# A change to a kernel

A Trainium2 kernel in Tile for eight cores. Each change is traced through the code before it is run; then its result is given, and at the end why.

## The inputs

From the reference program:

~~~python
D_MODEL = 2048
BATCH = 1
SEQ = 256
DEPTH = 1
PLE_DIM = 256
D_FF = ((8 * D_MODEL // 3 + 255) // 256) * 256
MIX_WIDTH = D_MODEL
GDN_HEAD_DIM = 128
GDN_WIDTH = MIX_WIDTH // 2
GDN_HEADS = GDN_WIDTH // GDN_HEAD_DIM
SSM_HEAD_DIM = 64
SSM_WIDTH = MIX_WIDTH - GDN_WIDTH
SSM_HEADS = SSM_WIDTH // SSM_HEAD_DIM
SSM_GROUPS = 2
SSM_STATE = 128
CONV_K = 4
CHUNK = 64
EPS = 1e-6
GDN_QKV_DIM = 3 * GDN_WIDTH
SSM_XBC_DIM = SSM_WIDTH + 2 * SSM_GROUPS * SSM_STATE
IN_SIZES = (GDN_QKV_DIM, GDN_WIDTH, GDN_HEADS, GDN_HEADS, SSM_WIDTH, SSM_XBC_DIM, SSM_HEADS)
IN_DIM = sum(IN_SIZES)
IN_SPLITS = tuple(int(s) for s in np.cumsum(IN_SIZES)[:-1])
kernel_name = 'hybrid_gdn_ssd_macaron_block'
~~~

The reference program's inputs, by name, type and shape, before any split over the cores:

~~~text
x: bfloat16 [1, 256, 2048]
p: bfloat16 [1, 1, 256, 256]
ffn1_norm: bfloat16 [1, 2048]
ffn1_w_gate: bfloat16 [1, 2048, 5632]
ffn1_w_up: bfloat16 [1, 2048, 5632]
ffn1_w_down: bfloat16 [1, 5632, 2048]
mix_norm: bfloat16 [1, 2048]
w_in: bfloat16 [1, 2048, 6688]
gdn_conv_w: bfloat16 [1, 4, 3072]
gdn_a_log: bfloat16 [1, 8]
gdn_dt_bias: bfloat16 [1, 8]
gdn_out_norm: bfloat16 [1, 128]
ssm_conv_w: bfloat16 [1, 4, 1536]
ssm_conv_b: bfloat16 [1, 1536]
ssm_a_log: bfloat16 [1, 16]
ssm_dt_bias: bfloat16 [1, 16]
ssm_d: bfloat16 [1, 16]
ssm_out_norm: bfloat16 [1, 1024]
w_out: bfloat16 [1, 2048, 2048]
ffn2_norm: bfloat16 [1, 2048]
ffn2_w_gate: bfloat16 [1, 2048, 5632]
ffn2_w_up: bfloat16 [1, 2048, 5632]
ffn2_w_down: bfloat16 [1, 5632, 2048]
ple_norm: bfloat16 [1, 2048]
ple_w_gate: bfloat16 [1, 2048, 2048]
ple_w_proj: bfloat16 [1, 256, 2048]
ple_post_norm: bfloat16 [1, 2048]
final_norm: bfloat16 [2048]
~~~

## The kernel

This version passes the check below.

~~~python
import concourse.bass as bass
from concourse import mybir
C = ("core_a", "core_b", "hbm")
BF = mybir.dt.bfloat16
F32 = mybir.dt.float32
I32 = mybir.dt.int32
ALU = mybir.AluOpType
ACT = mybir.ActivationFunctionType
G = [list(range(8))]
EPS = 1e-6
def input_shard_spec():
    return {
        "ffn1_w_gate": (None, None, C),
        "ffn1_w_up": (None, None, C),
        "ffn1_w_down": (None, C, None),
        "ffn2_w_gate": (None, None, C),
        "ffn2_w_up": (None, None, C),
        "ffn2_w_down": (None, C, None),
        "ple_w_gate": (None, None, C),
        "ple_w_proj": (None, None, C),
        "gdn_a_log": (None, C),
        "gdn_dt_bias": (None, C),
        "ssm_a_log": (None, C),
        "ssm_dt_bias": (None, C),
        "ssm_d": (None, C),
        "ssm_out_norm": (None, C),
    }
def kernel(tc, ins, outs):
    nc = tc.nc
    pools = []
    def pool(name, bufs=1, psum=False):
        p = (tc.psum_pool if psum else tc.sbuf_pool)(name=name, bufs=bufs)
        pools.append(p)
        return p.__enter__()
    cst = pool("cst")
    wp = pool("wp")
    act = pool("act")
    wk = pool("wk", bufs=2)
    w1 = pool("w1", bufs=1)
    acc = pool("acc", bufs=3, psum=True)
    sma = pool("sma", bufs=3, psum=True)
    smb = pool("smb", bufs=2, psum=True)
    half = [0]
    tf = pool("tf", bufs=3)
    bg = pool("bg", bufs=4)
    def accp(shape=(128, 512), dt=F32):
        return acc.tile(list(shape), dt, name="accp")
    def smp(shape=(128, 512), dt=F32):
        return (sma, smb)[half[0]].tile(list(shape), dt, name=f"smp{half[0]}")
    mm = nc.tensor.matmul
    nc.scalar.preload_act_table_set("natural_log_exp_and_others")
    V = nc.vector
    S = nc.scalar
    P = nc.gpsimd
    bias = cst.tile([128, 4], F32, name="bias")
    for i, v in enumerate((1.0, EPS, 128.0 * EPS * EPS)):
        V.memset(bias[:, i:i + 1], v)
    one, eps, eps2 = (bias[:, i:i + 1] for i in range(3))
    def rsq(out, in_, alpha, beta=eps):
        S.activation(out, in_, ACT.Ln, scale=alpha, bias=beta)
        S.activation(out, out, ACT.Exp, scale=-0.5)
    def sigmoid(out, in_):
        n = out.shape[0]
        V.tensor_scalar(out=out, in0=in_, scalar1=-43.0, scalar2=None, op0=ALU.max)
        S.activation(out, out, ACT.Exp, scale=-1.0)
        S.activation(out, out, ACT.Ln, bias=one[0:n])
        S.activation(out, out, ACT.Exp, scale=-1.0)
    wca = cst.tile([128, 6, 256], BF, name="wca")
    def load_wca(i, n):
        src = ins[n][:] if n == "final_norm" else ins[n][0]
        nc.sync.dma_start(out=wca[:, i, :], in_=src.rearrange("(c f) -> c f", f=256).unsqueeze(1).to_broadcast([8, 16, 256]))
    load_wca(0, "ffn1_norm")
    wq, wdmas, consts = [], [], []
    def wload(out, in_):
        wq.append((out, in_))
    def issue(n, after=None):
        for _ in range(min(n, len(wq))):
            out, in_ = wq.pop(0)
            d = nc.sync.dma_start(out=out, in_=in_)
            for dep in [after] if after else [w.ins.name for w in wdmas[-3:-2]]:
                tc.add_manual_dep(d.ins, dep, mybir.DependencyInfo(mybir.DependencyClass.Sync, mybir.DependencyReason.DATA), reason="pace")
            after = None
            wdmas.append(d)
            if len(wdmas) > 3:
                for _ in range(2):
                    if consts:
                        consts.pop(0)()
    def load_gu(l):
        tiles = []
        g, u = ins[f"ffn{l}_w_gate"][0], ins[f"ffn{l}_w_up"][0]
        for j, o, n, kk in ((0, 0, 256, 8), (1, 256, 448, 4)):
            t = wp.tile([128, 16, 2 * n], BF, name=f"gu{j}")
            for s, src in ((0, g), (1, u)):
                for k in range(0, 16, kk):
                    wload(t[:, k:k + kk, s * n:(s + 1) * n],
                          src[k * 128:(k + kk) * 128, o:o + n].rearrange("(k p) f -> p k f", p=128))
            tiles.append(t)
        return tiles
    def load_down(l):
        t = wp.tile([128, 6, 2048], BF, name="wd")
        d = ins[f"ffn{l}_w_down"][0]
        for k in range(5):
            wload(t[:, k, :], d[k * 128:(k + 1) * 128, :])
        wload(t[0:64, 5, :], d[640:704, :])
        return t
    gu1 = load_gu(1)
    wd1 = load_down(1)
    issue(1)
    pid_s = nc.sync.partition_id()
    xo = act.tile([128, 2, 256], BF, name="xo")
    for h in range(2):
        nc.sync.dma_start(out=xo[:, h, :],
                          in_=ins["x"][0, bass.ds(pid_s * 16 + h * 128, 16), :].rearrange("a (c f) -> c a f", f=256))
    issue(2)
    rows2 = cst.tile([32, 128], BF, name="rows2")
    cb = cst.tile([1, 3, 128], BF, name="cb")
    sc = cst.tile([128, 8], BF, name="sc")
    p_in = act.tile([128, 2, 256], BF, name="p_in", tag="t_p")
    wpj = wk.tile([128, 2, 256], BF, name="wpj", tag="sg")
    gs = pid_s // 4
    hsl, gsl = bass.ds(pid_s * 128, 128), bass.ds(gs * 128, 128)
    scw = ins["ssm_conv_w"][0]
    D = nc.sync.dma_start
    consts += [
        lambda: D(out=p_in[:], in_=ins["p"][0, 0].rearrange("(h p) f -> p h f", p=128)),
        lambda: D(out=wpj[:], in_=ins["ple_w_proj"][0].rearrange("(k p) f -> p k f", p=128)),
        lambda: load_wca(4, "ple_post_norm"),
        lambda: load_wca(1, "mix_norm"),
        lambda: D(out=rows2[12:16, :], in_=scw[:, hsl]),
        lambda: D(out=rows2[24:25, :], in_=ins["ssm_out_norm"][:, :]),
        lambda: D(out=rows2[25:26, :], in_=ins["gdn_out_norm"][:, :]),
    ]
    for s_ in range(3):
        consts.append(lambda s_=s_: D(out=rows2[s_ * 4:s_ * 4 + 4, :], in_=ins["gdn_conv_w"][0][:, s_ * 1024:(s_ + 1) * 1024][:, hsl]))
    for s_ in range(2):
        consts.append(lambda s_=s_: D(out=rows2[16 + s_ * 4:20 + s_ * 4, :], in_=scw[:, 1024 + s_ * 256:1280 + s_ * 256][:, gsl]))
    for c0, n, w in ((0, "gdn_a_log", 1), (1, "ssm_a_log", 2), (3, "gdn_dt_bias", 1), (4, "ssm_dt_bias", 2), (6, "ssm_d", 2)):
        consts.append(lambda c0=c0, n=n, w=w: D(out=sc[:, c0:c0 + w], in_=ins[n][0:1, :].to_broadcast([128, w])))
    consts += [
        lambda: D(out=cb[0:1, 0, :], in_=ins["ssm_conv_b"][:, hsl]),
        lambda: D(out=cb[0:1, 1, :], in_=ins["ssm_conv_b"][:, 1024:1280][:, gsl]),
        lambda: D(out=cb[0:1, 2, :], in_=ins["ssm_conv_b"][:, 1280:1536][:, gsl]),
        lambda: load_wca(2, "ffn2_norm"),
        lambda: load_wca(3, "ple_norm"),
        lambda: load_wca(5, "final_norm"),
    ]
    win = wp.tile([128, 16, 1056], BF, name="win", tag="win")
    W = ins["w_in"][0]
    wcols = [(0, pid_s * 128), (1, pid_s * 128 + 1024), (2, pid_s * 128 + 2048), (3, pid_s * 128 + 5136),
             (4, gs * 128 + 6160), (5, gs * 128 + 6416), (7, pid_s * 128 + 4112), (6, pid_s * 128 + 3072)]
    wload(win[:, :, 1024:1040], W[:, 4096:4112].rearrange("(k p) f -> p k f", p=128))
    wload(win[:, :, 1040:1056], W[:, 6672:6688].rearrange("(k p) f -> p k f", p=128))
    for i, o in wcols:
        for k in (0, 8):
            wload(win[:, k:k + 8, i * 128:(i + 1) * 128],
                  W[k * 128:(k + 8) * 128, bass.ds(o, 128)].rearrange("(k p) f -> p k f", p=128))
    wo = wp.tile([128, 2, 2048], BF, name="wo")
    for i in range(2):
        wload(wo[:, i, :], ins["w_out"][0][bass.ds(pid_s * 128 + i * 1024, 128), :])
    gu2 = load_gu(2)
    wd2 = load_down(2)
    wpl = wp.tile([128, 16, 256], BF, name="wpl", tag="win")
    for k in (0, 8):
        wload(wpl[:, k:k + 8, :], ins["ple_w_gate"][0][k * 128:(k + 8) * 128, :].rearrange("(k p) f -> p k f", p=128))
    identf = cst.tile([128, 128], F32, name="identf")
    V.memset(identf[:], 1.0)
    P.affine_select(out=identf[:], in_=identf[:], pattern=[[-1, 128]], compare_op=ALU.is_equal, fill=0.0, base=0, channel_multiplier=1)
    e16 = cst.tile([128, 16], F32, name="e16")
    V.tensor_reduce(out=e16[:], in_=identf[:].rearrange("p (r a) -> p a r", a=16), axis=mybir.AxisListType.X, op=ALU.add)
    e16f = cst.tile([128, 8, 16], F32, name="e16f")
    V.tensor_copy(e16f[:], e16[:].unsqueeze(1).to_broadcast([128, 8, 16]))
    ident = cst.tile([128, 128], BF, name="ident")
    V.tensor_copy(ident[:], identf[:])
    sel = cst.tile([128, 8, 8, 16], BF, name="sel")
    def late_constants1():
        V.memset(rows2[:], 0.0)
        V.memset(sel[:], 0.0)
        V.memset(ones[:], 1.0)
        V.memset(onesf[:], 1.0)
        V.memset(msk[:], 1.0)
        V.memset(cin[:, :, 0:3], 0.0)
        V.memset(bia4[:], 0.0)
        for c in range(8):
            V.tensor_copy(sel[:, c, c, :], e16[:])
        V.memset(um[:], 1.0)
        P.affine_select(out=um[:], in_=um[:], pattern=[[1, 128]], compare_op=ALU.is_ge, fill=0.0, base=0, channel_multiplier=-1)
        V.tensor_scalar(out=mneg[:, 0, :], in0=um[:], scalar1=-1.0, scalar2=1e30, op0=ALU.add, op1=ALU.mult)
        V.tensor_scalar(out=mneg[:, 1, :], in0=um[:], scalar1=1e30, scalar2=None, op0=ALU.mult)
        for i, n in ((0, 16), (1, 32), (2, 64)):
            nb = 128 // n
            P.affine_select(out=msk[:, i, :], in_=msk[:, i, :], pattern=[[-n, nb], [0, n]], compare_op=ALU.is_ge, fill=0.0, base=0, channel_multiplier=1)
            P.affine_select(out=msk[:, i, :], in_=msk[:, i, :], pattern=[[n, nb], [0, n]], compare_op=ALU.is_ge, fill=0.0, base=n - 1, channel_multiplier=-1)
        for i in (3, 2, 1):
            V.tensor_sub(msk[:, i, :], msk[:, i, :], msk[:, i - 1, :])
    def late_constants2():
        for j, o in ((0, pid_v), (1, pid_v * 2 + 16), (2, pid_v * 2 + 17)):
            V.tensor_copy(selm[:, j:j + 1], identf[0:32, bass.ds(o, 1)])
        V.tensor_scalar(out=selm[:, 3:4], in0=identf[0:32, bass.ds(pid_v + 8, 1)], scalar1=-1.0, scalar2=None, op0=ALU.mult)
        ps = smp((128, 32), BF)
        nc.tensor.transpose(ps[:], rows2[:], ident[0:32, 0:32])
        V.tensor_copy(pc[:], ps[:])
        for i in range(24):
            V.tensor_scalar(out=dg[:, i, :], in0=ident[:], scalar1=pc[:, i:i + 1], scalar2=None, op0=ALU.mult)
        V.tensor_copy(scf[:], sc[:])
        V.tensor_copy(bia4[:, 0:3], sc[:, 3:6])
        S.activation(nega[:], scf[:, 0:3], ACT.Exp)
        V.tensor_scalar(out=nega[:], in0=nega[:], scalar1=-1.0, scalar2=None, op0=ALU.mult)
        for r in range(2):
            V.tensor_copy(dsk[r * 64:(r + 1) * 64, :], scf[r * 64:(r + 1) * 64, 6 + r:7 + r])
    ones = cst.tile([128, 128], BF, name="ones")
    onesf = cst.tile([1, 128], F32, name="onesf")
    um = cst.tile([128, 128], F32, name="um")
    mneg = cst.tile([128, 2, 128], F32, name="mneg")
    msk = cst.tile([128, 4, 128], BF, name="msk")
    selm = cst.tile([32, 4], F32, name="selm")
    pc = cst.tile([128, 32], F32, name="pc")
    dg = cst.tile([128, 24, 128], BF, name="dg")
    scf = cst.tile([128, 8], F32, name="scf")
    bia4 = cst.tile([128, 4], F32, name="bia4")
    nega = cst.tile([128, 3], F32, name="nega")
    dsk = cst.tile([128, 1], F32, name="dsk")
    cin = cst.tile([128, 6, 259], BF, name="cin")
    def bcast(out, in_, stream, **pat):
        with tc.collective(replica_groups=G, shared_outs=[out], sems=1, stream=stream) as cc:
            cc.remote_dma_broadcast_einops(out, in_, remote_sem=cc.sems[0], **pat)
            cc.wait_inc(cc.sems[0], 16, acquire=[out])
    def val(g):
        while True:
            try:
                next(g)
            except StopIteration as e:
                return e.value
    def sumsq(h_ap, n=1):
        ss = wk.tile([128, n], F32, name=f"ss{n}")
        for i in range(n):
            junk = wk.tile([128, 256], BF, name="junk")
            S.activation(junk[:], h_ap if n == 1 else h_ap[:, i, :], ACT.Square, accum_out=ss[:, i:i + 1])
        yield
        pt = smp((128, n))
        mm(pt[:], e16f[:].rearrange("p r a -> p (r a)"), ss[:], start=True, stop=True)
        rstd = wk.tile([128, n], F32, name=f"rstd{n}")
        rsq(rstd[:], pt[:], 1.0 / 2048)
        return rstd
    def norm_ag(hc, ni, h, dst):
        rstd = val(sumsq(hc))
        y = wk.tile([128, 256], BF, name="y")
        V.scalar_tensor_tensor(out=y[:], in0=hc, scalar=rstd[:], in1=wca[:, ni, :], op0=ALU.mult, op1=ALU.mult)
        yield
        half[0] = h
        pt = smp((128, 2, 128), BF)
        for hh in range(2):
            nc.tensor.transpose(pt[:, hh, :], y[:, hh * 128:(hh + 1) * 128], ident[:])
        own = wk.tile([128, 16, 16], BF, name="own")
        V.tensor_copy(own[:].rearrange("p (c hh) a -> p hh c a", hh=2), pt[:].rearrange("p hh (c a) -> p hh c a", a=16))
        bcast(dst[:, h], own[:], "AB"[h], repeat="R p k a -> S p R k a")
    def norm_ag2(hc, ni, dst):
        rstd = val(sumsq(hc, 2))
        own = wk.tile([128, 2, 16, 16], BF, name="own2", tag="dec")
        for h in range(2):
            y = wk.tile([128, 256], BF, name="y")
            V.scalar_tensor_tensor(out=y[:], in0=hc[:, h, :], scalar=rstd[:, h:h + 1], in1=wca[:, ni, :], op0=ALU.mult, op1=ALU.mult)
            pt = smp((128, 2, 128), BF)
            for hh in range(2):
                nc.tensor.transpose(pt[:, hh, :], y[:, hh * 128:(hh + 1) * 128], ident[:])
            cp = V.tensor_copy(own[:, h].rearrange("p (c hh) a -> p hh c a", hh=2), pt[:].rearrange("p hh (c a) -> p hh c a", a=16))
        bcast(dst[:], own[:], "A", repeat="R p h k a -> S p h R k a")
        return cp
    def ffn(gu, yT, halves, hid, fts):
        h0, n = halves[0], len(halves)
        N = 128 * n
        tsl = slice(h0 * 128, h0 * 128 + N)
        def rhs(kt):
            if n == 2:
                return yT[:, :, :, kt, :].rearrange("p h r a -> p (h r) a")
            return yT[:, h0, :, kt, :]
        for ft in fts:
            t, nn, o = (gu[0], 256, ft * 128) if ft < 2 else (gu[1], 448, (ft - 2) * 128)
            if ft < 5:
                pgu = accp((128, 2, N)) if n == 1 else accp((128, 2, 256))
                for s in range(2):
                    for kt in range(16):
                        mm(pgu[:, s, :], t[:, kt, s * nn + o:s * nn + o + 128], rhs(kt), start=kt == 0, stop=kt == 15)
                    if s == 0:
                        yield
                pg, pu, M = pgu[:, 0, :], pgu[:, 1, :], 128
            else:
                pgu = accp((128, N))
                for kt in range(16):
                    for s in range(2):
                        mm(pgu[s * 64:(s + 1) * 64, :], t[:, kt, s * nn + o:s * nn + o + 64], rhs(kt), start=kt == 0, stop=kt == 15)
                pg, pu, M = pgu[0:64, :], pgu[64:128, :], 64
            th = tf.tile([128, 256], F32, name="th", tag="tf")
            sigmoid(th[0:M, 0:N], pg)
            V.tensor_tensor(out=th[0:M, 0:N], in0=th[0:M, 0:N], in1=pg, op=ALU.mult)
            V.tensor_tensor(out=hid[0:M, ft, tsl], in0=th[0:M, 0:N], in1=pu, op=ALU.mult)
            yield
    def partial(h, n, ops, part):
        po = accp()
        for i, (l, r) in enumerate(ops):
            mm(po[:], l, r, start=i == 0, stop=i == len(ops) - 1)
        if n % 2:
            V.tensor_copy(part[:, n * 512:(n + 1) * 512], po[:])
        else:
            S.copy(part[:, n * 512:(n + 1) * 512], po[:])
    def down(wd, hid, h, part, n):
        ks = [128] * 5 + [64]
        partial(h, n, [(hid[0:K, ft, h * 128:(h + 1) * 128], wd[0:K, ft, n * 512:(n + 1) * 512]) for ft, K in enumerate(ks)], part)
    def send(part, h):
        rc = bg.tile([128, 2048], BF, name="rc", tag="big")
        bcast(rc[:], part[:], "AB"[h], rearrange="R (S a) f -> S (R a) f")
        return rc
    def new_part():
        return bg.tile([128, 2048], BF, name="part", tag="big")
    def reduce_norm(rc, scale, hold, hnew, ni, h, dst):
        half[0] = h
        pr = smp((128, 256))
        for c in range(8):
            mm(pr[:], sel[:, c].rearrange("p c a -> p (c a)"), rc[:, c * 256:(c + 1) * 256], start=c == 0, stop=c == 7)
        V.scalar_tensor_tensor(out=hnew, in0=pr[:], scalar=scale, in1=hold, op0=ALU.mult, op1=ALU.add)
        yield
        half[0] = h
        yield from norm_ag(hnew, ni, h, dst)
    def run(g):
        for _ in g:
            pass
    un = act.tile([128, 2, 256], F32, name="un")
    ur = act.tile([128, 2, 256], BF, name="ur", tag="t_p")
    def ple1():
        pT = wk.tile([128, 2, 2, 128], BF, name="pT", tag="dec")
        pt = smp((128, 2, 2, 128), BF)
        for k in range(2):
            for h in range(2):
                nc.tensor.transpose(pt[:, k, h, :], p_in[:, h, k * 128:(k + 1) * 128], ident[:])
        V.tensor_copy(pT[:], pt[:])
        uo = wk.tile([128, 2, 256], BF, name="uo", tag="dec")
        pu = smp((128, 2, 256))
        for h in range(2):
            for k in range(2):
                mm(pu[:, h, :], pT[:, k, h, :], wpj[:, k, :], start=k == 0, stop=k == 1)
        S.copy(uo[:], pu[:])
        bcast(ur[:], uo[:], "B", rearrange="R (S a) h f -> S (R a) h f")
    def ple2():
        ru = yield from sumsq(ur[:], 2)
        for h in range(2):
            V.scalar_tensor_tensor(out=un[:, h, :], in0=ur[:, h, :], scalar=ru[:, h:h + 1], in1=wca[:, 4, :], op0=ALU.mult, op1=ALU.mult)
    Sg = act.tile([128, 128], BF, name="Sg")
    Ss = act.tile([128, 128], BF, name="Ss")
    h2 = act.tile([128, 2, 256], F32, name="h2")
    st = [{}, {}]
    h1 = act.tile([128, 2, 256], F32, name="h13")
    yT2 = act.tile([128, 2, 8, 16, 16], BF, name="yTb")
    def scalars(h):
        pz = smp((32, 128))
        for kt in range(16):
            mm(pz[:], win[:, kt, 1024:1056], yT2[:, h, :, kt, :], start=kt == 0, stop=kt == 15)
        abT = w1.tile([32, 128], F32, name="abT")
        V.tensor_copy(abT[:], pz[:])
        yield
        pab = smp((128, 4))
        mm(pab[:], abT[:], selm[:], start=True, stop=True)
        yield
        xi = wk.tile([128, 4], F32, name="xi")
        V.tensor_tensor(out=xi[:], in0=pab[:], in1=bia4[:], op=ALU.add)
        sp = wk.tile([128, 4], F32, name="sp")
        V.scalar_tensor_tensor(out=sp[:], in0=xi[:], scalar=-1.0, in1=xi[:], op0=ALU.mult, op1=ALU.min)
        S.activation(sp[:], sp[:], ACT.Exp)
        S.activation(sp[:], sp[:], ACT.Ln, bias=one)
        V.scalar_tensor_tensor(out=sp[:], in0=xi[:], scalar=0.0, in1=sp[:], op0=ALU.max, op1=ALU.add)
        bet = wk.tile([128, 1], F32, name="bet")
        S.activation(bet[:], sp[:, 3:4], ACT.Exp, scale=-1.0)
        g3 = wk.tile([128, 3], F32, name="g3")
        V.tensor_tensor(out=g3[:], in0=sp[:, 0:3], in1=nega[:], op=ALU.mult)
        g3b = tf.tile([128, 3, 128], F32, name="g3b", tag="tf")
        V.tensor_copy(g3b[:], g3[:].unsqueeze(2).to_broadcast([128, 3, 128]))
        pgc = smp((128, 4, 128))
        for r in range(3):
            mm(pgc[:, r, :], g3b[:, r, :], um[:], start=True, stop=True)
        mm(pgc[:, 3, 0:3], um[:], g3[:], start=True, stop=True)
        yield
        gc = wk.tile([128, 3], F32, name="gc")
        V.tensor_copy(gc[:], pgc[:, 3, 0:3])
        aT = tf.tile([128, 4, 128], F32, name="aT", tag="tf")
        for r, q, m in ((3, 0, 1), (0, 0, 0), (1, 1, 0), (2, 2, 0)):
            V.scalar_tensor_tensor(out=aT[:, r, :], in0=pgc[:, q, :], scalar=gc[:, q:q + 1], in1=mneg[:, m, :], op0=ALU.subtract, op1=ALU.add)
        dec = wk.tile([128, 4, 128], BF, name="dec")
        S.activation(dec[:, 3, :], aT[:, 3, :], ACT.Exp, scale=-1.0)
        S.activation(dec[:, 0:3, :], aT[:, 0:3, :], ACT.Exp)
        ex = wk.tile([128, 3], F32, name="ex")
        eR = None
        if h == 0:
            V.tensor_tensor(out=ex[:], in0=pgc[:, 0:3, 127], in1=gc[:], op=ALU.subtract)
            S.activation(ex[:], ex[:], ACT.Exp)
        else:
            S.activation(ex[:], gc[:], ACT.Exp)
            eR = w1.tile([128, 3, 128], BF, name="eR")
            S.activation(eR[:], pgc[:, 0:3, :], ACT.Exp)
        st[h].update(dt=sp, bet=bet, dec=dec, ex=ex, eR=eR)
    def proj(h, b):
        pp = accp((128, 3, 128))
        for i in range(3):
            f = b * 3 + i
            for kt in range(16):
                mm(pp[:, i, :], win[:, kt, f * 128:(f + 1) * 128], yT2[:, h, :, kt, :], start=kt == 0, stop=kt == 15)
            yield
        S.copy(cin[:, b * 3:b * 3 + 3, 3 + h * 128:131 + h * 128], pp[:])
    def conv(h, b):
        pcv = smp((128, 3, 128))
        for i in range(3):
            f = b * 3 + i
            for t in range(4):
                mm(pcv[:, i, :], dg[:, f * 4 + t, :], cin[:, f, h * 128 + t:h * 128 + t + 128], start=t == 0, stop=t == 3 and b == 0)
            if b == 1:
                mm(pcv[:, i, :], cb[0:1, i, :], ones[0:1, :], start=False, stop=True)
        th = tf.tile([128, 3, 128], F32, name="thc", tag="tf")
        sigmoid(th[:], pcv[:])
        o = wk.tile([128, 3, 128], BF, name=f"s2{b}")
        V.tensor_tensor(out=o[:], in0=th[:], in1=pcv[:], op=ALU.mult)
        st[h]["AB"[b]] = o
        yield
    def gates(h):
        pz = accp((128, 2, 128))
        for i in (1, 0):
            for kt in range(16):
                mm(pz[:, i, :], win[:, kt, (6 + i) * 128:(7 + i) * 128], yT2[:, h, :, kt, :], start=kt == 0, stop=kt == 15)
            yield
        sg = wk.tile([128, 2, 128], F32, name="sg", tag="sg")
        sigmoid(sg[:], pz[:])
        V.tensor_tensor(out=sg[:], in0=sg[:], in1=pz[:], op=ALU.mult)
        st[h]["sg"] = sg
    def gdn1(h):
        d = st[h]
        sA, dec, ex, bet = d["A"], d["dec"], d["ex"], d["bet"]
        sq = wk.tile([128, 2, 128], BF, name="sq")
        V.tensor_tensor(out=sq[:, 1, :], in0=sA[:, 1, :], in1=sA[:, 1, :], op=ALU.mult)
        pn = smp((128, 1))
        mm(pn[:], sq[:, 1, :], ones[:, 0:1], start=True, stop=True)
        pk = smp((128, 2, 128))
        mm(pk[:], sA[:, 1, :], sA[:, 0:2, :], start=True, stop=True)
        pT2 = smp((128, 2, 128), BF)
        nc.tensor.transpose(pT2[:, 0, :], sA[:, 1, :], ident[:])
        nc.tensor.transpose(pT2[:, 1, :], sA[:, 2, :], ident[:])
        yield
        rk = wk.tile([128, 1], F32, name="rk")
        rsq(rk[:], pn[:], 1.0)
        beta = wk.tile([128, 2], F32, name="beta")
        V.tensor_scalar(out=beta[:, 0:1], in0=bet[:], scalar1=rk[:], scalar2=rk[:], op0=ALU.mult, op1=ALU.mult)
        L = wk.tile([128, 128], BF, name="L")
        V.scalar_tensor_tensor(out=L[:], in0=pk[:, 1, :], scalar=beta[:, 0:1], in1=dec[:, 3, :], op0=ALU.mult, op1=ALU.mult)
        V.tensor_scalar(out=beta[:, 1:2], in0=bet[:], scalar1=rk[:], scalar2=None, op0=ALU.mult)
        d.update(sq=sq, beta=beta, L=L, pk=pk, pT2=pT2)
    def gdn2(h):
        d = st[h]
        sA, dec, ex, beta, sq, pk = d["A"], d["dec"], d["ex"], d["beta"], d["sq"], d["pk"]
        QT = wk.tile([128, 128], BF, name="QT")
        V.tensor_tensor(out=QT[:], in0=pk[:, 0, :], in1=dec[:, 0, :], op=ALU.mult)
        pT2 = d["pT2"]
        kd = wk.tile([128, 128], BF, name="kd")
        if h == 0:
            V.tensor_scalar(out=kd[:], in0=pT2[:, 0, :], scalar1=ex[:, 0:1], scalar2=None, op0=ALU.mult)
        else:
            V.tensor_scalar(out=kd[:], in0=pT2[:, 0, :], scalar1=ex[:, 0:1], scalar2=beta[:, 0:1], op0=ALU.mult, op1=ALU.mult)
        vb = wk.tile([128, 128], BF, name="vb")
        V.tensor_scalar(out=vb[:], in0=pT2[:, 1, :], scalar1=beta[:, 1:2], scalar2=None, op0=ALU.mult)
        V.scalar_tensor_tensor(out=sq[:, 0, :], in0=sA[:, 0, :], scalar=128.0 * 128.0 * EPS, in1=sA[:, 0, :], op0=ALU.mult, op1=ALU.mult)
        d.update(QT=QT, kd=kd, vb=vb)
        if h == 1:
            qd = w1.tile([128, 128], BF, name="qd")
            V.tensor_tensor(out=qd[:], in0=sA[:, 0, :], in1=d["eR"][:, 0, :], op=ALU.mult)
            d["qd"] = qd
    def ssm1(h):
        d = st[h]
        sB, dec, ex, dt, sg = d["B"], d["dec"], d["ex"], d["dt"], d["sg"]
        pT2 = smp((128, 2, 128), BF)
        nc.tensor.transpose(pT2[:, 0, :], sB[:, 0, :], ident[:])
        if h == 0:
            nc.tensor.transpose(pT2[:, 1, :], sB[:, 1, :], ident[:])
        xt = wk.tile([128, 2, 64], BF, name="xt")
        V.tensor_copy(xt[:].rearrange("p r f -> p (r f)"), pT2[:, 0, :])
        if h == 0:
            Bt = w1.tile([128, 128], BF, name="Bt")
            V.tensor_copy(Bt[:], pT2[:, 1, :])
            xd = w1.tile([128, 2, 64], BF, name="xd")
            for r in range(2):
                V.tensor_scalar(out=xd[:, r, :], in0=pT2[:, 0, r * 64:(r + 1) * 64], scalar1=ex[:, 1 + r:2 + r], scalar2=dt[:, 1 + r:2 + r], op0=ALU.mult, op1=ALU.mult)
        pcb = smp((128, 128))
        mm(pcb[:], sB[:, 1, :], sB[:, 2, :], start=True, stop=True)
        yield
        M = wk.tile([128, 2, 128], BF, name="M")
        for r in range(2):
            V.scalar_tensor_tensor(out=M[:, r, :], in0=dec[:, 1 + r, :], scalar=dt[:, 1 + r:2 + r], in1=pcb[:], op0=ALU.mult, op1=ALU.mult)
        py = smp((128, 128))
        if h == 1:
            Cd = w1.tile([128, 2, 128], BF, name="Cd")
            V.tensor_tensor(out=Cd[:], in0=d["eR"][:, 1:3, :], in1=sB[:, 2, :].unsqueeze(1).to_broadcast([128, 2, 128]), op=ALU.mult)
        for r in range(2):
            rr = slice(r * 64, (r + 1) * 64)
            mm(py[rr, :], xt[:, r, :], M[:, r, :], start=True, stop=h == 0)
            if h == 1:
                mm(py[rr, :], Ss[:, rr], Cd[:, r, :], start=False, stop=True)
        if h == 0:
            pst = smp((128, 128))
            mm(pst[:], Bt[:], xd[:].rearrange("p r f -> p (r f)"), start=True, stop=True)
            S.copy(Ss[:], pst[:])
        yield
        yo = wk.tile([128, 128], F32, name="yo")
        V.scalar_tensor_tensor(out=yo[:], in0=sB[:, 0, :], scalar=dsk[:], in1=py[:], op0=ALU.mult, op1=ALU.add)
        V.tensor_tensor(out=yo[:], in0=yo[:], in1=sg[:, 1, :], op=ALU.mult)
        y2 = wk.tile([128, 128], BF, name="y2")
        S.activation(y2[:], yo[:], ACT.Square)
        pyy = smp((1, 128))
        mm(pyy[:], ones[:, 0:1], y2[:], start=True, stop=True)
        sr = w1.tile([1, 128], F32, name="sr")
        V.tensor_copy(sr[:], pyy[:])
        qa = bg.tile([1, 8, 128], F32, name="qa", tag="big")
        bcast(qa[:], sr[:], "AB"[h], repeat="R p f -> S p R f")
        d.update(yo=yo, qa=qa)
        yield
    def ssm2(h):
        d = st[h]
        yo, qa = d["yo"], d["qa"]
        gq = w1.tile([1, 128], F32, name="gq")
        V.tensor_reduce(out=gq[:], in_=qa[:, bass.ds((pid_v // 4) * 4, 4), :].rearrange("p r f -> p f r"), axis=mybir.AxisListType.X, op=ALU.add)
        prs = smp((128, 128))
        mm(prs[:], onesf[:], gq[:], start=True, stop=True)
        rs = tf.tile([128, 128], F32, name="rs", tag="tf")
        rsq(rs[:], prs[:], 1.0 / 512)
        yS = wk.tile([128, 128], BF, name="yS")
        V.scalar_tensor_tensor(out=yS[:], in0=yo[:], scalar=pc[:, 24:25], in1=rs[:], op0=ALU.mult, op1=ALU.mult)
        d["yS"] = yS
        yield
    def inverse(h):
        d = st[h]
        L = d["L"]
        pP = smp((128, 128), BF)
        nc.tensor.transpose(pP[:], L[:], ident[:])
        yield
        PP = wk.tile([128, 2, 128], BF, name=f"PP{h}")
        V.tensor_tensor(out=PP[:, 1, :], in0=L[:], in1=msk[:, 0, :], op=ALU.mult)
        V.tensor_tensor(out=PP[:, 0, :], in0=pP[:], in1=msk[:, 0, :], op=ALU.mult)
        pq = smp((128, 4, 128))
        mm(pq[:, 2, :], PP[:, 1, :], PP[:, 0, :], start=True, stop=True)
        mm(pq[:, 3, :], PP[:, 0, :], PP[:, 1, :], start=True, stop=True)
        yield
        X = wk.tile([128, 2, 128], BF, name=f"X{h}")
        V.tensor_tensor(out=X[:], in0=ident[:].unsqueeze(1).to_broadcast([128, 2, 128]), in1=PP[:], op=ALU.subtract)
        PP = wk.tile([128, 2, 128], BF, name=f"PP{h}")
        V.tensor_copy(PP[:], pq[:, 2:4, :])
        Lm = wk.tile([128, 3, 128], BF, name="Lm")
        for k in range(3):
            pq = smp((128, 4, 128))
            if k < 2:
                mm(pq[:, 2, :], PP[:, 1, :], PP[:, 0, :], start=True, stop=True)
                mm(pq[:, 3, :], PP[:, 0, :], PP[:, 1, :], start=True, stop=True)
            mm(pq[:, 0, :], X[:, 1, :], PP[:, 0, :], start=True, stop=True)
            mm(pq[:, 1, :], PP[:, 0, :], X[:, 1, :], start=True, stop=True)
            yield
            if k < 2:
                PP = wk.tile([128, 2, 128], BF, name=f"PP{h}")
                S.copy(PP[:], pq[:, 2:4, :])
            Xn = wk.tile([128, 2, 128], BF, name=f"X{h}")
            V.tensor_tensor(out=Xn[:], in0=pq[:, 0:2, :], in1=X[:], op=ALU.add)
            X = Xn
            V.tensor_tensor(out=Lm[:, k, :], in0=msk[:, k + 1, :], in1=L[:], op=ALU.mult)
        for l in range(1, 4):
            pY = smp((128, 128))
            mm(pY[:], Lm[:, l - 1, :], X[:, 0, :], start=True, stop=True)
            yield
            Y = wk.tile([128, 128], BF, name="Y")
            S.copy(Y[:], pY[:])
            px = smp((128, 2, 128))
            mm(px[:, 0, :], X[:, 1, :], Y[:], start=True, stop=True)
            nx = 2 if l < 3 else 1
            if nx == 2:
                mm(px[:, 1, :], Y[:], X[:, 1, :], start=True, stop=True)
            yield
            Xn = wk.tile([128, 2, 128], BF, name=f"X{h}")
            V.tensor_tensor(out=Xn[:, 0:nx, :], in0=X[:, 0:nx, :], in1=px[:, 0:nx, :], op=ALU.subtract)
            X = Xn
        d["XT"] = X
    def gdn3(h):
        d = st[h]
        XT, vb, kd, QT, sg, sq = d["XT"][:, 0, :], d["vb"], d["kd"], d["QT"], d["sg"], d["sq"]
        u = wk.tile([128, 128], BF, name="u")
        pu_ = smp((128, 128))
        po = smp((128, 128))
        if h == 0:
            mm(pu_[:], XT, vb[:], start=True, stop=True)
            yield
            V.tensor_copy(u[:], pu_[:])
            mm(po[:], u[:], QT[:], start=True, stop=True)
            pS = smp((128, 128))
            mm(pS[:], kd[:], u[:], start=True, stop=True)
            yield
            S.copy(Sg[:], pS[:])
        else:
            pw = smp((128, 128))
            mm(pw[:], kd[:], XT, start=True, stop=True)
            yield
            nw = w1.tile([128, 128], BF, name="nw")
            V.tensor_scalar(out=nw[:], in0=pw[:], scalar1=-1.0, scalar2=None, op0=ALU.mult)
            mm(pu_[:], XT, vb[:], start=True, stop=False)
            mm(pu_[:], nw[:], Sg[:], start=False, stop=True)
            mm(po[:], Sg[:], d["qd"][:], start=True, stop=False)
            yield
            V.tensor_copy(u[:], pu_[:])
            mm(po[:], u[:], QT[:], start=False, stop=True)
            yield
        so = wk.tile([128, 128], BF, name="so")
        S.activation(so[:], po[:], ACT.Square)
        og = tf.tile([128, 128], F32, name="og", tag="tf")
        V.scalar_tensor_tensor(out=og[:], in0=po[:], scalar=pc[:, 25:26], in1=sg[:, 0, :], op0=ALU.mult, op1=ALU.mult)
        pso = smp((128, 128))
        mm(pso[:], ones[:], sq[:, 0, :], start=True, stop=False)
        mm(pso[:], ones[:], so[:], start=False, stop=True)
        yield
        ro = tf.tile([128, 128], F32, name="ro", tag="tf")
        rsq(ro[:], pso[:], 1.0 / 128, eps2)
        oG = wk.tile([128, 128], BF, name="oG")
        V.tensor_tensor(out=oG[:], in0=og[:], in1=ro[:], op=ALU.mult)
        d["oG"] = oG
    def out_proj(h):
        d = st[h]
        part = new_part()
        for n in range(4):
            c = slice(n * 512, (n + 1) * 512)
            partial(h, n, [(d["yS"][:], wo[:, 1, c]), (d["oG"][:], wo[:, 0, c])], part)
            if n % 2:
                yield
        rc[h] = send(part, h)
    def downs(wd, hid, h):
        part = new_part()
        for n in range(4):
            down(wd, hid, h, part, n)
            if n < 3:
                yield
        rc[h] = send(part, h)
        yield
    def ple_gate(h):
        pg = accp((128, 2, 128))
        for i in range(2):
            for kt in range(16):
                mm(pg[:, i, :], wpl[:, kt, i * 128:(i + 1) * 128], yT4[:, h, :, kt, :], start=kt == 0, stop=kt == 15)
            if i == 0:
                yield
        tg = tf.tile([128, 2, 128], F32, name="tg", tag="tf")
        sigmoid(tg[:], pg[:])
        yield
        ptg = smp((128, 2, 128))
        for i in range(2):
            nc.tensor.transpose(ptg[:, i, :], tg[:, i, :], identf[:])
        gb = wk.tile([128, 256], BF, name="gb", tag="s20")
        V.tensor_copy(gb[:], ptg[:].rearrange("p i f -> p (i f)"))
        gr = wk.tile([128, 256], BF, name="gr", tag="s21")
        bcast(gr[:], gb[:], "AB"[h], rearrange="R (S a) f -> S (R a) f")
        yield
        h4 = tf.tile([128, 256], F32, name="h4", tag="tf")
        V.tensor_tensor(out=h4[:], in0=gr[:], in1=un[:, h, :], op=ALU.mult)
        V.tensor_tensor(out=h4[:], in0=h4[:], in1=h3[:, h, :], op=ALU.add)
        rf = yield from sumsq(h4[:])
        fo = wk.tile([128, 256], BF, name="fo", tag="own")
        V.scalar_tensor_tensor(out=fo[:], in0=h4[:], scalar=rf[:], in1=wca[:, 5, :], op0=ALU.mult, op1=ALU.mult)
        fa = bg.tile([128, 8, 256], BF, name="fa", tag="big")
        bcast(fa[:], fo[:], "AB"[h], repeat="R p f -> S p R f")
        o = outs[0][0, h * 128:(h + 1) * 128, :].rearrange("(r a) (c f) -> c a r f", a=16, f=256)
        for c in range(8):
            (nc.sync, nc.scalar)[c % 2].dma_start(out=o[c], in_=fa[c * 16:(c + 1) * 16, :, :])
    rc = [None, None]
    def on(h, *gens):
        for g in gens:
            while True:
                half[0] = h
                try:
                    next(g)
                except StopIteration:
                    break
                yield
    def step(g):
        next(g)
        yield
    def take(g, n=1):
        for _ in range(n):
            if next(g, g) is g:
                return False
        return True
    def call(f, *a):
        f(*a)
        yield from ()
    def chain(*gens):
        for g in gens:
            yield from g
    def renorm(h, scale, hold, hnew, ni, dst):
        yield from reduce_norm(rc[h], scale, hold[:, h, :], hnew[:, h, :], ni, h, dst)
    h3 = act.tile([128, 2, 256], F32, name="h13")
    yT1 = act.tile([128, 2, 8, 16, 16], BF, name="yTa")
    hid1 = act.tile([128, 6, 256], BF, name="hid")
    with tc.manual_schedule(engines={mybir.EngineType.PE}):
        cp = norm_ag2(xo, 0, yT1)
        pid_v = nc.vector.partition_id()
        late_constants1()
        issue(len(wq), after=cp.ins.name)
        ple1()
        run(ffn(gu1, yT1, (0, 1), hid1, (0, 1)))
        g = ple2()
        next(g)
        run(ffn(gu1, yT1, (0, 1), hid1, (2,)))
        run(g)
        run(ffn(gu1, yT1, (0, 1), hid1, (3,)))
        late_constants2()
        run(ffn(gu1, yT1, (0,), hid1, (4, 5)))
        run(on(0, downs(wd1, hid1, 0)))
        run(ffn(gu1, yT1, (1,), hid1, (4, 5)))
        gA = on(0, renorm(0, 0.5, xo, h1, 1, yT2))
        dB = on(1, downs(wd1, hid1, 1))
        take(gA)
        take(dB)
        take(gA)
        take(dB)
        run(gA)
        run(dB)
        gB = on(1, renorm(1, 0.5, xo, h1, 1, yT2))
        sA_ = on(0, scalars(0))
        take(sA_)
        pA = on(0, proj(0, 0), proj(0, 1))
        take(pA, 3)
        take(gB)
        take(sA_)
        take(pA)
        take(gB)
        take(sA_)
        take(pA)
        run(gB)
        run(pA)
        run(on(0, conv(0, 0)))
        run(on(0, gates(0)))
        run(on(0, conv(0, 1)))
        run(sA_)
        yT3 = act.tile([128, 2, 8, 16, 16], BF, name="yTa")
        main = on(0, gdn1(0), call(gdn2, 0), inverse(0), gdn3(0), out_proj(0))
        sB_ = scalars(1)
        fill = chain(on(0, ssm1(0)),
                     on(1, step(sB_), proj(1, 0), step(sB_)), on(0, ssm2(0)), on(1, step(sB_), proj(1, 1), sB_, conv(1, 0), gates(1), conv(1, 1),
                        gdn1(1), call(gdn2, 1), inverse(1), gdn3(1), out_proj(1)))
        while take(main):
            take(fill)
        hid2 = act.tile([128, 6, 256], BF, name="hid")
        yT4 = act.tile([128, 2, 8, 16, 16], BF, name="yTb")
        main, gA = fill, on(0, renorm(0, 1.0, h1, h2, 2, yT3))
        fA = on(0, ffn(gu2, yT3, (0,), hid2, range(6)), downs(wd2, hid2, 0))
        fill = chain(on(1, ssm1(1)), gA, on(1, ssm2(1)), fA)
        while take(main):
            take(fill)
        take(fill, 3)
        gB = on(1, renorm(1, 1.0, h1, h2, 2, yT3))
        while take(gB):
            take(fill)
        run(fill)
        fB = on(1, ffn(gu2, yT3, (1,), hid2, range(6)), downs(wd2, hid2, 1))
        take(fB, 3)
        gA = on(0, renorm(0, 0.5, h2, h3, 3, yT4))
        while take(gA):
            take(fB)
        take(fB, 3)
        eA = on(0, ple_gate(0))
        while take(eA):
            take(fB, 2)
        run(fB)
        run(on(1, renorm(1, 0.5, h2, h3, 3, yT4), ple_gate(1)))
    for p in reversed(pools):
        p.__exit__(None, None, None)
~~~

## The check

Each version is built for the chip and then run in the instruction-level simulator with its race detector on. The run must end, and the outputs must be finite and agree with the reference within bounds. A version can fail by a data race, a semaphore race, a deadlock, NaN or inf, wrong values, a read of memory that it has not written, or a refusal by the build. The simulator fills memory that was never written with NaN and refuses most reads of bytes that still belong to an earlier tile. Tile gives a tile its slot at its first write; tiles of one tag take their slots in the order in which the code first writes them, while other ready work may be reordered; a deadlock over slots is found when the kernel is built. The race detector takes semaphore waits and drains, with what follows from them, as order. Queue order serves between TensorE's matmuls and transposes, except in the row-tile case below; on another engine it does not order a compute instruction's write after an earlier compute instruction's read, whatever the distance. It also counts as data races, when nothing orders them, two engines on one PSUM bank and 32-partition quadrant, reads included; two matmuls from different row tiles of one tiling mode into one bank and quadrant; and two Pool instructions in which different Q7 cores both read or both write the same 16 partitions, the cores being counted from each operand's start partition. A wait on an engine's compute instruction covers its earlier compute instructions. Most reads of SBUF or PSUM bytes last written under another tensor's name are refused, padding included.

## Change 1, to the kernel above

~~~diff
--- before.py
+++ after.py
@@ -200,7 +200,7 @@
         nc.tensor.transpose(ps[:], rows2[:], ident[0:32, 0:32])
         V.tensor_copy(pc[:], ps[:])
         for i in range(24):
-            V.tensor_scalar(out=dg[:, i, :], in0=ident[:], scalar1=pc[:, i:i + 1], scalar2=None, op0=ALU.mult)
+            P.tensor_scalar(out=dg[:, i, :], in0=ident[:], scalar1=pc[:, i:i + 1], scalar2=0.0, op0=ALU.mult, op1=ALU.add)
         V.tensor_copy(scf[:], sc[:])
         V.tensor_copy(bia4[:, 0:3], sc[:, 3:6])
         S.activation(nega[:], scf[:, 0:3], ACT.Exp)
@@ -719,21 +719,22 @@
         run(dB)
         gB = on(1, renorm(1, 0.5, xo, h1, 1, yT2))
         sA_ = on(0, scalars(0))
+        cA0, cA1 = on(0, conv(0, 0)), on(0, conv(0, 1))
+        pA = on(0, proj(0, 0), proj(0, 1), gates(0))
         take(sA_)
-        pA = on(0, proj(0, 0), proj(0, 1))
-        take(pA, 3)
+        take(pA, 4)
+        run(cA0)
+        take(sA_)
         take(gB)
+        take(pA)
         take(sA_)
         take(pA)
         take(gB)
-        take(sA_)
         take(pA)
+        run(cA1)
         run(gB)
+        run(sA_)
         run(pA)
-        run(on(0, conv(0, 0)))
-        run(on(0, gates(0)))
-        run(on(0, conv(0, 1)))
-        run(sA_)
         yT3 = act.tile([128, 2, 8, 16, 16], BF, name="yTa")
         main = on(0, gdn1(0), call(gdn2, 0), inverse(0), gdn3(0), out_proj(0))
         sB_ = scalars(1)
@@ -746,9 +747,14 @@
         yT4 = act.tile([128, 2, 8, 16, 16], BF, name="yTb")
         main, gA = fill, on(0, renorm(0, 1.0, h1, h2, 2, yT3))
         fA = on(0, ffn(gu2, yT3, (0,), hid2, range(6)), downs(wd2, hid2, 0))
-        fill = chain(on(1, ssm1(1)), gA, on(1, ssm2(1)), fA)
+        fill = chain(on(1, ssm1(1)), on(1, ssm2(1)), fA)
+        n = 0
         while take(main):
-            take(fill)
+            n += 1
+            if n in (3, 5, 7):
+                take(gA)
+            else:
+                take(fill)
         take(fill, 3)
         gB = on(1, renorm(1, 1.0, h1, h2, 2, yT3))
         while take(gB):
~~~

### Trace

1. The diff, in order.
 - Hunk 1: the 24 `dg[:, i, :]` writes move from Vector to Pool, with `scalar2=0.0, op1=ALU.add`. SBUF tiles `ident`, `pc`, `dg`.
 - Hunk 2: `conv(0, 0)`, `gates(0)`, `conv(0, 1)` and `scalars(0)` are interleaved with `proj` and `gB`. PSUM tags `accp`, `smp0`, `smp1`; SBUF `cin`, tags `tf`, `sg`, `s20`, `s21`.
 - Hunk 3: `gA` leaves the `fill` chain and is taken at n = 3, 5, 7. It touches `rc[0]`, `h2`, `yT3`, tag `big`.

2. Hunk 1, operand legality. `dg` is bf16 [128, 24, 128] in `cst`, `ident` bf16, `pc` F32, all SBUF. `pc` receives `V.tensor_copy(pc[:], ps[:])`, so Pool never reads the PSUM tile `ps`; the Trainium skill's PSUM page forbids GpSimd there, and this avoids it. Adding 0.0 to x*pc leaves the value, apart from the sign of a zero. Columns 0 to 23 of `pc` come from rows 0 to 23 of `rows2`, filled by the conv weight loads after a zero memset.

3. Can the 24 Pool writes race? Each goes to its own `dg[:, i, :]`, from partition 0 over 128 partitions, with inputs starting at partition 0. The GPSIMD page gives core k partitions 16k to 16k+15, so each core touches its own slice in every one. `pc` is Vector to Pool and `dg` Pool to TensorE; both dependences are tracked through tiles and receive semaphores. Pool waiting on `pc` waits on a transpose earlier in TensorE order, which waits on constant loads; none needs a later Pool instruction. Closed.

4. Hunk 2, is `cin` written before `conv`? `proj(0, 0)` yields three times, then runs `S.copy(cin[:, 0:3, 3:131])`, and `proj(0, 1)` reaches its first yield on the fourth take. So `take(pA, 4)` emits that copy before `run(cA0)`. The next takes are i = 1 and i = 2 of `proj(0, 1)`; the third emits `S.copy(cin[:, 3:6, ...])` and the first gate half. `run(cA1)` follows that third take. The columns 0 to 2 are zeroed in `late_constants1`. Both convs read written bytes.

5. `scalars(0)` yields after `abT`, after `pab`, after `pgc`. Three takes are made, then `run(sA_)` reads `pgc` and fills `st[0]`. `run(pA)` sets `sg`, the convs set "A" and "B". `gdn1(0)` comes after all of them, so no key is missing.

6. Could `smp0`, three slots, deadlock? First writes in order: `pz`, `pcv`(0,0), `pab`, `pgc`, `pcv`(0,1). `pgc` reuses a slot such as that of `pz`, freed by the `abT` copy. `pcv`(0,1) needs one of `pcv`(0,0) or `pab`; their readers are the sigmoid/multiply and `xi`, with no TensorE work behind them. `pgc` itself is read by `gc`, `aT`, `ex`, again without a later matmul. `gB` allocates from `smp1`, since `on(1, ...)` sets `half`. `accp` sees `pp`, `pp`, `pz`: three slots, each drained by its own copy or sigmoid.

7. Tag `tf`, three slots: `thc`, `g3b`, `thc`, `aT`. `g3b` is freed by the `pgc` matmuls, emitted in the same take; `thc` by `o`. When `aT` asks for a slot, the first `thc` can be free. Tag `sg` follows `wpj`, last read in `ple1`. No cycle.

8. Hunk 3, the counts. First loop: `main` yields gdn1 1, inverse 2+3+6 = 11, gdn3(0) 3, out_proj 2, total 17. `fill` gets 17 takes: ssm1(0) 3, step 1, proj 3, step 1 (8), ssm2(0) 1 (9), step 1 (10), proj 3 (13), conv 1 (14), gates 2 (16), conv(1,1) 1 (17). Thus `st[1]["B"]` and `sg` exist when `ssm1(1)` begins, and `rc[0]` was set as `main` ended.

9. Second loop: remaining `main` yields gdn1 1, inverse 11, gdn3(1) 4, out_proj 2, total 18. `gA` takes: n = 3 reaches the yield after `hnew`, n = 5 the yield after `y`, n = 7 ends with the transposes and `bcast(dst[:, h], ...)`. Does `fA` read `yT3` earlier? `fill` is taken at n = 1, 2, 4 (ssm1), 6 (ssm2), so `fA` first runs at n = 8, one after the broadcast. The order holds by a single trip. `yS` for half 1 is set at n = 6; `out_proj(1)` starts on the seventeenth main take.

10. Two slots of `smp1` now have a changed interleave. n = 1: `pn`, `pk`, `pT2`, then ssm1's `pT2` and `pcb`; n = 2: `pP`, `py`; n = 3: first `pq`; n = 4: the k=0 `pq`, then `pyy`; n = 6: `prs`. At n = 4, `pq` wants the slot of `py` or of the first `pq`. `py` is read by `yo`, whose code comes later in that trip, but `yo` needs only `sB`, `dsk`, `py`; the first `pq` is read by the `PP` copy. Neither requires a later matmul, so TensorE waits and goes on. `prs` waits for `qa`, whose sends follow `pyy`, already earlier in every core's TensorE order.

11. After the loop `fA` has had 11 takes, which is exactly the ffn yields (5*2+1). `take(fill, 3)` then covers three down yields; the send moves into the `gB` loop or `run(fill)`. `rc[0]` is next used by the later `gA`, after `run(fill)`. `rc[1]` is set as `main` ends, before `gB`. Tag `big`, four slots, order: `qa`1, part, rc1, part(down), rc(down). part(down) needs `rc`0 released, read by `gA` at n = 3; rc(down) needs `qa`1 released, read by `ssm2(1)`. Both precede. Stream use stays in one order on every core.

12. `tf` with `og`, `th`, `ro` interleaved: `th` is written only after both gate and up matmuls and freed by `hid`; `og` waits for `ro`, whose `pso` precedes it on TensorE. No cycle with three slots.

13. Weighing: no fault found. The riskiest new access is the read of `yT3` half 0 by `fA`, closed by `if n in (3, 5, 7)` against the four yields of ssm1 and ssm2. The remaining doubt lies in Pool's form of `tensor_scalar` and the slot order at build. A pass is expected.

Verdict before the run: it passes the check (chance of passing: 82 in 100).

### Result

The version passed the check.

## Why change 1 passed

A near version read memory that it had not written, or went out of bounds:

~~~text
concourse.bass_interp.WorkerFailure: Worker process crashed during simulation: 2 (exit code 1), 3 (exit code 1), 4 (exit code 1), 5 (exit code 1), 6 (exit code 1), 7 (exit code 1)
Worker 2 raised RuntimeError: Attempt to read data for sbuf tensor cin_175 (id: 40) accessed memory that's partially uninitialized
(The other workers' errors are in this exception's `raised`, and on stderr.)
~~~

From that version to this one:

~~~diff
--- before.py
+++ after.py
@@ -726,11 +726,11 @@
         run(cA0)
         take(sA_)
+        take(gB)
+        take(pA)
+        take(sA_)
         take(pA)
         take(gB)
         take(pA)
-        take(sA_)
-        take(gB)
         run(cA1)
-        take(pA)
         run(gB)
         run(sA_)
~~~

The place that the near version got wrong is `run(cA1)`. `conv(0, 1)` reads `cin[:, f, h * 128 + t:h * 128 + t + 128]` for f = 3 to 5. Columns 0 to 2 come from the memset in `late_constants1`; columns 3 to 130 come only from `S.copy(cin[:, b * 3:b * 3 + 3, 3 + h * 128:131 + h * 128], pp[:])` in `proj(0, 1)`, which runs after that generator's third yield.

In this version `take(pA, 4)` emits block 0's copy and f = 3. Two single takes emit f = 4 and f = 5. The third single take, the last line before `run(cA1)`, resumes past the third yield, emits the copy of block 1 and goes on to the first gate half. So the bytes are written in code order before the conv, and the tracked dependence makes TensorE wait.

The near version has only two single takes of `pA` before `run(cA1)`, with the third after it. The copy for f = 3 to 5 had then not been emitted when the conv was. Its message, `cin_175` "partially uninitialized", fits that: the three leading columns were zeroed, the other columns that the conv reads were not yet written. The rule, that a read is ordered after only the writes emitted before it, is how Tile tracks dependences; the order of emission is from the code, and the refusal of unwritten bytes is from the message.

On a chip. No chip run of this version is shown, and a pass in the simulator leaves that open.

The trace in hindsight. The forecast was right. Step 4 decided it: four takes, then three single takes, the third emitting the copy to `cin[:, 3:6, ...]` before `run(cA1)`. Step 8's 17 first-loop yields (1 + 11 + 3 + 2) hold, and so do step 9's 18 and the order of `gA`'s last take at n = 7 before `fA` at n = 8. Step 11's count stands too: the `fill` takes at n = 8 to 18 are 11, and ffn yields 5*2+1 = 11. The pass settles step 13's doubt over Pool's `tensor_scalar` and the slot order at build.

To carry over. When generator calls are interleaved by hand, count the takes up to each consumer and check that the producer has been resumed past the yield that precedes its final write, since the copy after the last yield needs one more take than there are yields.
